# A change to a kernel

A Trainium2 kernel in Tile. Each change is traced through the code before it is run; then its result is given, and at the end why.

## The inputs

From the reference program:

~~~python
D_MODEL = 1024
BATCH = 1
SEQ = 256
DEPTH = 1
DEC_BATCH = 1
DEC_SEQ = 2048
PAST_LEN = 512
GRID_W = 64
EXPAND = 2
D_MIX = EXPAND * D_MODEL
D_SSD = D_MIX // 2
D_CONF = D_MIX - D_SSD
SSD_HEAD_DIM = 64
SSD_HEADS = D_SSD // SSD_HEAD_DIM
SSD_GROUPS = 2
HEADS_PER_GROUP = SSD_HEADS // SSD_GROUPS
D_STATE = 128
SSD_CONV_W = 5
SSD_CONV_CH = D_SSD + 2 * SSD_GROUPS * D_STATE
CHUNK = 128
N_DIR = 2
CONF_CONV_W = 31
EPS = 1e-6
I_Z = D_SSD
I_XBC = I_Z + SSD_CONV_CH
I_DT = I_XBC + N_DIR * SSD_HEADS
I_GA = I_DT + D_CONF
I_GB = I_GA + D_CONF
IN_COLS = I_GB + D_CONF
kernel_name = "hybrid_ssd_conformer_diffusion_step"
_drawn_inputs = setup_inputs
def setup_inputs(seed: int = 0) -> dict:
    key = jax.random.key(seed)
    ks = jax.random.split(key, 24)
    f32 = jnp.float32
    nrm = lambda k, shape, s: jax.random.normal(k, shape, f32) * s
    dt0 = jnp.exp(jax.random.uniform(ks[12], (DEPTH, N_DIR, SSD_HEADS), f32,
                                     np.log(1e-3).astype(np.float32), np.log(1e-1).astype(np.float32)))
    return {
        "x_prompt": nrm(ks[0], (BATCH, SEQ, D_MODEL), 1.0),
        "x_sample": nrm(ks[1], (DEC_BATCH, DEC_SEQ, D_MODEL), 1.0),
        "state_ssd": nrm(ks[2], (DEC_BATCH, DEPTH, N_DIR, SSD_HEADS, SSD_HEAD_DIM, D_STATE), 0.1),
        "c": nrm(ks[3], (DEC_BATCH, D_MODEL), 1.0),
        "c_ctx": nrm(ks[4], (D_MODEL,), 1.0),
        "w_mod": nrm(ks[5], (DEPTH, D_MODEL, 3 * D_MODEL), 0.2 * D_MODEL ** -0.5),
        "b_mod": nrm(ks[6], (DEPTH, 3 * D_MODEL), 0.02),
        "g_pre": 1.0 + nrm(ks[7], (DEPTH, D_MODEL), 0.1),
        "g_post": 1.0 + nrm(ks[8], (DEPTH, D_MODEL), 0.1),
        "w_in": nrm(ks[9], (DEPTH, D_MODEL, IN_COLS), D_MODEL ** -0.5),
        "ssd_conv_w": nrm(ks[10], (DEPTH, SSD_CONV_W, SSD_CONV_CH), SSD_CONV_W ** -0.5),
        "ssd_conv_b": nrm(ks[11], (DEPTH, SSD_CONV_CH), 0.01),
        "ssd_a_log": jnp.log(jax.random.uniform(ks[13], (DEPTH, N_DIR, SSD_HEADS), f32, 1.0, 16.0)),
        "ssd_dt_bias": dt0 + jnp.log(-jnp.expm1(-dt0)),
        "ssd_d": 1.0 + nrm(ks[14], (DEPTH, SSD_HEADS), 0.1),
        "ssd_norm_g": 1.0 + nrm(ks[15], (DEPTH, D_SSD), 0.1),
        "conf_conv_w": nrm(ks[16], (DEPTH, CONF_CONV_W, D_CONF), CONF_CONV_W ** -0.5),
        "conf_conv_b": nrm(ks[17], (DEPTH, D_CONF), 0.01),
        "conf_ln_g": 1.0 + nrm(ks[18], (DEPTH, D_CONF), 0.1),
        "conf_ln_b": nrm(ks[19], (DEPTH, D_CONF), 0.01),
        "w_out": nrm(ks[20], (DEPTH, D_MIX, D_MODEL), D_MIX ** -0.5),
    }
def setup_inputs(seed=0):
    import zlib
    import numpy as np
    out = dict(_drawn_inputs(seed))
    spreads = {}
    factors = {'state_ssd': 8.0,
     'g_post': 5.111,
     'ssd_conv_b': 3.146,
     'ssd_d': 7.882,
     'ssd_norm_g': 5.106,
     'conf_conv_b': 8.0,
     'conf_ln_g': 8.0,
     'conf_ln_b': 64.0}
    for name, (base, spread) in spreads.items():
        noise = np.random.default_rng([zlib.crc32(name.encode()), seed]).standard_normal(out[name].shape)
        drawn = base * np.exp(spread * noise) if base else spread * noise
        out[name] = __import__('jax').numpy.asarray(drawn.astype(out[name].dtype))
    for name, factor in factors.items():
        out[name] = (out[name] * factor).astype(out[name].dtype)
    return out
~~~

## The kernel

This version passes the check below. Parts that the changes do not touch are left out, as marked.

~~~python
from contextlib import ExitStack
import concourse.bass as bass
import concourse.tile as tile
from concourse import mybir
from concourse.masks import make_identity
from concourse._compat import with_exitstack
F32 = mybir.dt.float32
F32R = mybir.dt.float32r
BF16 = mybir.dt.bfloat16
AF = mybir.ActivationFunctionType
ALU = mybir.AluOpType
MUL, ADD, SUB, MAX, MIN = ALU.mult, ALU.add, ALU.subtract, ALU.max, ALU.min
PSUM = bass.MemoryType.PSUM
DRAM = bass.MemoryType.DRAM
P = 128
D = 1024
KT = D // P
NH = 16
HD = 64
NT = 18
NCTX = 2
LAT = 2048
EPS = 1e-6
HT = (10, 8)
TOK = (0, 256, 768, 1280, 1792)
BNS = (256, 512, 512, 512, 512)
ORDER = ((1, 2, 0), (3, 4))
SLOT = (0, 1, 2, 2, 1)
RAWO = (2, 260, 772, 130, 642)
NF = 3
PREP = 16
Z0, XBC0, DT0, GA0, GB0, GS0 = 0, 1024, 2560, 2592, 3616, 4640
WCOL = [c + j * 128 for c, n in ((XBC0, 12), (GA0, 8), (GB0, 8), (Z0, 8), (GS0, 8)) for j in range(n)]
NCT = 12
N1 = 1280
N2 = 1152
# ... lines 37 to 43 stand in the diff
    steps, x, y = [], 0, 0
    for _ in range(na + nb):
        if y * na >= x * nb and x < na or y >= nb:
            steps.append(a)
            x += 1
        else:
            steps.append(b)
            y += 1
    return steps
def take(gen, n):
    for _ in range(n):
        yield next(gen, None)
class InOrder:
    def __init__(self, tc, eng):
        self._tc, self._eng, self.on = tc, eng, False
    def here(self, name, *a, **k):
        return self._tc.keep_in_program_order(getattr(self._eng, name)(*a, **k))
    def __getattr__(self, name):
        f = getattr(self._eng, name)
        if not self.on:
            return f
        return lambda *a, **k: self._tc.keep_in_program_order(f(*a, **k))
@with_exitstack
# ... lines 67 to 74 stand in the diff
    def bank(tag, name):
        return psp.tile([P, 512], F32, tag=tag, name=name, bufs=3 if tag == "mm" else 5)
    def dram(name, shape):
        return drp.tile(shape, F32, tag=name, name=name)
    XB = [dram(f"xb{h}", [NCT * P, n]) for h, n in ((0, N1), (1, N2))]
    HALO = dram("halo", [NCT, P, 130])
    ZS = [dram(f"zs{h}", [D, HT[h] * P]) for h in range(2)]
    GL = [dram(f"gl{j}", [P, NT * P]) for j in range(KT)]
    GS = [dram(f"gs{h}", [D, HT[h] * P]) for h in range(2)]
    CV = dram("cv", [D, NT * P])
    YP = [dram(f"yp{i}", [P, D]) for i in range(NT)]
    ST = [dram(f"st{i}", [P, D]) for i in range(NT)]
    LT = [dram(f"lt{h}", [HT[h] * 32, P]) for h in range(2)]
    EL = [dram(f"el{h}", [HT[h] * 32, P]) for h in range(2)]
    GGD = dram("ggd", [2, D])
    WHD = [dram(f"whd{t}", [P, D]) for t in range(len(WCOL))]
    WLD = [dram(f"wld{t}", [P, D]) for t in range(len(WCOL))]
    def xb_slice(i, c0, n):
        h = 0 if i < 9 else 1
        off = i * P if i < 2 else (258 + (i - 2) * P if i < 9 else (i - 9) * P)
        return XB[h][c0 * P:(c0 + n) * P, off:off + P].rearrange("(c p) t -> p c t", p=P)
    def place(i):
        return (0, i) if i < HT[0] else (1, i - HT[0])
    def chan_slice(buf, i):
        h, il = place(i)
        return buf[h][:, il * P:(il + 1) * P].rearrange("(c p) t -> p c t", p=P)
# ... lines 101 to 107 stand in the diff
    DMA.dma_start(cv, cols)
    nhalf = const.tile([P, 1], F32, name="nhalf")
    G.memset(nhalf, -0.5)
    ones = const.tile([P, P], F32, name="ones")
    G.memset(ones, 1.0)
    eTb = const.tile([P, NT, NH], F32, name="eTb")
    S1 = const.tile([P, 2, KT], F32, name="S1")
    SH = const.tile([P, 2, KT], F32, name="SH")
    b3 = lambda t: t.rearrange("p (h c) -> p h c", c=HD)
    bh = lambda t: t.unsqueeze(2).to_broadcast([P, 8, HD])
    def rstd_of(pool, ms, name):
        r = pool.tile([P, 1], F32, tag="rstd", name=name, bufs=4)
        G.tensor_tensor(r, ms, nhalf, ALU.pow)
        return r
    def decay_rows(dst, i, d):
        h, il = place(i)
        r0 = il * 32 + d * NH
        for j in range(2):
            src = EL[h][r0:r0 + NH, :].rearrange("(q j) l -> j q l", j=2)[j]
            DMA.dma_start(dst[j * HD:(j + 1) * HD], src.partition_broadcast(HD))
    def state_out(d, Ssrc, out):
        for g in range(2):
            ps = bank("ss", f"so{d}{g}")
            for c in range(4):
                T.transpose(ps[:, c * P:(c + 1) * P], Ssrc[g][:, c * P:(c + 1) * P], ident)
            so = out(f"son{d}{g}")
            S.copy(so, ps)
            DMA.dma_start(new_state[d, g * 8:(g + 1) * 8].rearrange("(c h) p n -> (h p) c n", h=2),
                          so.rearrange("p (c n) -> p c n", n=P))
    def state_in(d, Sdst, st):
        DMA.dma_start(st, state0[d].rearrange("(c h) p n -> (h p) c n", h=2))
        for g in range(2):
            ps = bank("ss", f"si{d}{g}")
            for c in range(4):
                T.transpose(ps[:, c * P:(c + 1) * P], st[:, 4 * g + c, :], ident)
            S.copy(Sdst[g], ps)
    ph_h = ExitStack()
    wp = ph_h.enter_context(tc.tile_pool(name="wp", bufs=1, side="right"))
    evp = ph_h.enter_context(tc.tile_pool(name="evp", bufs=1, side="right"))
    ph_b = [ExitStack() for _ in range(3)]
    hps = [None] * 3
    for b in (2, 1, 0):
        hps[b] = ph_b[b].enter_context(tc.tile_pool(name=f"hp{b}", bufs=1, side="right"))
    ph_a = ExitStack()
    pa = ph_a.enter_context(tc.tile_pool(name="pa", bufs=1))
    ph_c = ExitStack()
    cp = ph_c.enter_context(tc.tile_pool(name="cp", bufs=1, side="right"))
    def ev(name):
        return evp.tile([P, 512], F32, tag="ev", name=name, bufs=3)
    def big(name):
        return cp.tile([P, D], F32, tag="x4", name=name, bufs=3)
    def slab(name):
# ... lines 160 to 166 stand in the diff
    cfb2 = pa.tile([P, 8], F32, name="cfb2")
# ... lines 168 to 174 stand in the diff
    WB = pa.tile([P, NT, 32], F32, name="WB")
    WS = pa.tile([P, NT, 32], F32, name="WS")
    Sf = [pa.tile([P, 512], F32, name=f"Sf{g}") for g in range(2)]
    csl = cv[:, C_C:C_C + 16].rearrange("p (a k) -> p a k", k=8)
    S.activation(sc, csl, AF.Tanh, scale=0.5)
    V.tensor_scalar(sc, sc, 0.5, 0.5, MUL, ADD)
    V.tensor_tensor(sc, sc, csl, MUL)
    xin = {}
    def load_x(b):
# ... lines 184 to 229 stand in the diff
        hh = hps[SLOT[b]].tile([P, KT, BN], F32R, tag="a", name=f"hh{b}")
        hl = hps[SLOT[b]].tile([P, KT, BN], F32R, tag="b", name=f"hl{b}")
        out[b] = (hh, hl)
        a = 1 if b == 0 else 0
        rs = []
        ts = {}
        def load_t(k):
# ... lines 237 to 259 stand in the diff
        pr = bank("ss", f"pr{b}")
        for t in range(nt):
            T.matmul(pr[:, t * P:(t + 1) * P], rs[t].to_broadcast([P, P]), ident, start=True, stop=True)
        def split(k):
# ... lines 264 to 279 stand in the diff
    def dt_block(b, hb):
        o, BN = TOK[b], BNS[b]
        nt = BN // P
        hh, hl = hb[b]
        pd = bank("ss", f"pd{b}")
        for k in range(KT):
            w = wdt[:, k * 64:k * 64 + P]
            T.matmul(pd[:, :BN], w, hh[:, k, :], start=(k == 0), stop=False)
            T.matmul(pd[:, :BN], w, hl[:, k, :], start=False, stop=(k == KT - 1))
            if k % 2:
                yield
        d4 = ev(f"d4_{b}")
        S.copy(d4[:, :BN], pd[:, :BN])
        yield
        yield
        pt = bank("ss", f"pdt{b}")
        for t in range(nt):
            T.transpose(pt[:, t * P:(t + 1) * P], d4[:, t * P:(t + 1) * P], ident)
        t0 = place(o // P)[1]
# ... lines 299 to 305 stand in the diff
        flat = lambda w: w.bitcast(F32).rearrange("p k n -> p (k n)")
        if half:
# ... lines 308 to 321 stand in the diff
        cs = [XBC0 + ct * P for ct in range(NCT)]
        for j in range(8):
            cs += [GB0 + j * P, GA0 + j * P]
        cs += [Z0 + j * P for j in range(8)] + [GS0 + j * P for j in range(8)]
        wcols += [(half, c) for c in cs]
    wq = []
    def next_w():
        while len(wq) < 3 and wcols:
            wq.append(load_w(*wcols.pop(0)))
        return wq.pop(0)
    def mm_cm(ps, w, h):
        wh, wl = w
        hh, hl = h
        BN = hh.shape[2]
        for k in range(KT):
            T.matmul(ps[:, :BN], wh[:, k, :], hh[:, k, :], start=(k == 0), stop=False)
            T.matmul(ps[:, :BN], wh[:, k, :], hl[:, k, :], start=False, stop=False)
            T.matmul(ps[:, :BN], wl[:, k, :], hh[:, k, :], start=False, stop=(k == KT - 1))
            yield
    def dt_post(half):
        n = HT[half]
        sl = slice(half * HT[0], half * HT[0] + n)
        tb = pa.tile([P, D], F32, tag="xT", name=f"dtb{half}", bufs=1)
        dt = pa.tile([P, 512], F32, tag="yo", name=f"dtv{half}", bufs=1)[:, 0:n * 32].rearrange("p (i h) -> p i h", h=32)
# ... lines 346 to 350 left out
        V.tensor_tensor(v, v, rw[:, 0:32].unsqueeze(1).to_broadcast([P, n, 32]), ADD)
        V.scalar_tensor_tensor(e, v, -1.0, v, MUL, MAX)
        S.activation(e, e, AF.Exp, scale=-1.0)
        yield
        V.tensor_scalar(s, e, 2.0, None, ADD)
# ... lines 356 to 359 left out
        for m in (13, 11, 9, 7, 5, 3):
            V.scalar_tensor_tensor(q, q, 1.0 / m, s2, ADD, MUL)
        V.scalar_tensor_tensor(q, q, 1.0, s, ADD, MUL)
        V.tensor_scalar(dt, v, 0.0, None, MAX)
        V.scalar_tensor_tensor(dt, q, 2.0, dt, MUL, ADD)
# ... lines 365 to 368 left out
        V.tensor_scalar(e, v, 20.0, 0.0, ADD, MIN)
        V.tensor_tensor(ld, ld, e, ADD)
        V.tensor_tensor(la, dt, nega.unsqueeze(1).to_broadcast([P, n, 32]), MUL)
        yield
        pc = bank("ss", f"pc{half}")
        pt = bank("ss", f"pt{half}")
        tri = pa.tile([P, 512], F32, tag="sb", name=f"tri{half}", bufs=1)[:, 0:2 * P].rearrange("p (d l) -> p d l", d=2)
        for d in range(2):
            sg = 1 - 2 * d
            G.affine_select(tri[:, d, :], ones, pattern=[[sg, P]], compare_op=ALU.is_ge, fill=0.0, base=0,
                            channel_multiplier=-sg)
        for d in range(2):
            mat = tri[:, d, :]
            T.matmul(pc[:, d * n * NH:(d + 1) * n * NH], mat, la[:, :, d * NH:(d + 1) * NH], start=True, stop=True)
        T.matmul(pt[:, 0:n * 32], ones, la, start=True, stop=True)
# ... lines 384 to 389 left out
        V.tensor_tensor(e, ld, tot, ADD)
# ... lines 391 to 395 left out
        for a in range(-(-n // 4)):
            w = min(4, n - 4 * a) * 32
            pl = bank("ss", f"pl{half}{a}")
            T.transpose(pl[:w, 0:P], lcf[:, a * P:a * P + w], ident)
            lr = ev(f"lr{half}{a}")
# ... lines 401 to 405 left out
    def xbc_unit(half, ct, hb, tails):
        w = next_w()
        raw = slab(f"raw{half}_{ct}")
        if half == 0:
            G.memset(raw[:, 0:2], 0.0)
            G.memset(raw[:, 258:260], 0.0)
        else:
            DMA.dma_start(raw[:, 0:130], HALO[ct])
            G.memset(raw[:, 1154:1156], 0.0)
        for b in ORDER[half]:
            ps = bank("mm", f"xp{half}_{ct}_{b}")
            yield from mm_cm(ps, w, hb[b])
            S.copy(raw[:, RAWO[b]:RAWO[b] + BNS[b]], ps[:, 0:BNS[b]])
        tails.append(conv5(half, ct, raw))
    def conv5(half, ct, raw):
        n = N1 if half == 0 else N2
        a = slab(f"cva{half}_{ct}")
        S.activation(a[:, :n], raw[:, 0:n], AF.Identity, bias=cwh[:, C_CONVB + ct:C_CONVB + ct + 1],
                     scale=cwh[:, ct * 5:ct * 5 + 1])
# ... lines 425 to 427 left out
        for t in range(1, 5):
            V.scalar_tensor_tensor(a[:, :n], raw[:, t:t + n], cwh[:, ct * 5 + t:ct * 5 + t + 1], a[:, :n], MUL, ADD)
# ... lines 430 to 432 left out
        V.scalar_tensor_tensor(a[:, :n], raw[:, :n], 1.0, a[:, :n], ADD, MUL)
        DMA.dma_start(XB[half][ct * P:(ct + 1) * P, :], a[:, :n])
        yield
    def xbc_phase(half, first, hb, prep, tails, dtp):
        def tail_step():
            if tails and next(tails[0], 0) == 0:
                tails.pop(0)
                if tails:
                    next(tails[0], 0)
        nb = len(ORDER[half])
        dts = []
        for b in range(nb):
            s = 0
            dts.append(dt_block(ORDER[half][b], hb))
            for u in first:
                for _ in range(8):
                    s += 1
                    if half == 0 and b == 0 and u is not first[-1]:
                        continue
                    next(u)
                    if b < nb - 1 and s * PREP // (8 * NF) > (s - 1) * PREP // (8 * NF):
                        next(prep[b], None)
                    if s > 10 and s % 2 and dts:
                        next(dts[0], None)
            if b < nb - 1:
                for _ in prep[b]:
                    pass
                for _ in dts.pop(0):
                    pass
        for u in first:
            next(u, None)
        tail_step()
        dtp = chain([dts.pop(0), dtp])
        m = 0
        for _ in chain(xbc_unit(half, ct, hb, tails) for ct in range(NF, NCT)):
# ... lines 468 to 470 left out
            if m % 8 == 4:
                next(dtp, None)
        while tails:
            tail_step()
            next(dtp, None)
        for _ in dtp:
            pass
    gl_done = set()
    def gab_unit(half, j, hb):
# ... lines 480 to 482 left out
        for b in ORDER[half]:
            BN, o = BNS[b], TOK[b]
# ... lines 485 to 494 left out
    def silu_unit(half, c0, dst, j, hb, order=None):
        w = next_w()
        for b in order or ORDER[half]:
            BN, o = BNS[b], TOK[b] - half * HT[0] * P
# ... lines 499 to 504 left out
    def gate_rows():
# ... lines 506 to 518 left out
        for a in range(2):
            for n in range(2):
                ps = bank("ss", f"gp{a}{n}")
                cs = slice(n * 512, (n + 1) * 512)
                T.matmul(ps[0:1, :], ones[:, 0:1], acc[a][:, cs], start=True, stop=True)
                o = big(f"gr{a}{n}")[0:1, :512]
                V.tensor_tensor(o, ps[0:1, :], br[0][:, cs], ADD)
# ... lines 526 to 528 left out
    def ctx_conv(j, tile):
        g = tile(f"cg{j}")
        G.memset(g[:, 0:15], 0.0)
        G.memset(g[:, 271:286], 0.0)
# ... lines 533 to 535 left out
        w0 = C_CONFW + j * CW
        V.here("tensor_scalar", acc, g[:, 0:256], cv[:, w0:w0 + 1], cfb2[:, j:j + 1], MUL, ADD)
        for t in range(1, CW):
            V.here("scalar_tensor_tensor", acc, g[:, t:t + 256], cv[:, w0 + t:w0 + t + 1], acc, MUL, ADD)
# ... lines 540 to 546 left out
    def lat_load(j, lp):
# ... lines 548 to 550 left out
        for a in range(4):
            rs = slice(a * 32, (a + 1) * 32)
            src = bass.AP(tensor=wconv.tensor, offset=(j * 4 + a) * 64 * 32, ap=[[32, 32], [1, 1024]])
            DMA.dma_start(kd[rs].rearrange("p r g -> p (r g)"), src)
            DMA.dma_start(x[rs], GL[j][:, 256:].rearrange("(g a) (r w) -> a r g w", a=4, w=64)[a])
    def lat_conv(j, lp, cbb, more):
        if j not in lat_in:
            lat_load(j, lp)
        kd, x = lat_in.pop(j)
        yield
        kt = lp.tile([P, 32, 32], F32, tag="kt", name=f"kt{j}", bufs=1)
        S.copy(kt[:, :, ::-1].rearrange("p g r -> p r g"), kd)
# ... lines 563 to 566 left out
        for h in range(2):
            ps = {a: bank("ss", f"cp{j}_{a}") for a in (2 * h, 2 * h + 1)}
            for q in range(8):
                for u in range(4):
                    for a in ps:
                        rs = slice(a * 32, (a + 1) * 32)
                        T.matmul(ps[a][u * 32:(u + 1) * 32, q * 64:(q + 1) * 64], kt[rs, u * 8 + q, :], x[rs, u * 8 + q, :],
                                 start=True, stop=True)
            yield
            for a in ps:
                V.scalar_tensor_tensor(vt[:, a::4, :], ps[a].rearrange("p (c w) -> p c w", w=64), 0.5,
                                       cbb[:, j, a::4].unsqueeze(2).to_broadcast([P, 8, 64]), MUL, ADD)
            yield
        for u in range(4):
            c0 = j * P + u * 32
            DMA.dma_start(CV[c0:c0 + 32, 256:].rearrange("c (r w) -> r c w", w=64), vt[u * 32:(u + 1) * 32])
    def pass_a(i):
        half, il = place(i)
        xT = pa.tile([P, 8, P], F32, tag="xT", name=f"xT{i}", bufs=1)
        DMA.dma_start(xT, xb_slice(i, 0, 8))
        bc = pa.tile([P, 4, P], F32, tag="bc", name=f"bc{i}", bufs=2)
        DMA.dma_start(bc, xb_slice(i, 8, 4))
        el = {}
        if i != 0:
            for g in range(2):
                el[g] = pa.tile([P, 4, P], F32, tag=f"el{g}", name=f"el{i}{g}", bufs=1)
        E = {}
        def load_lb(g, hq):
            for d in range(2):
                lb = pa.tile([P, 4, P], F32, tag=f"lb{d}", name=f"lb{i}{g}{hq}{d}", bufs=4)
                r0 = il * 32 + d * NH + g * 8 + hq * 4
                S.dma_start(lb.rearrange("p h l -> p (h l)"),
                              LT[half][r0:r0 + 4, :].rearrange("h l -> (h l)").partition_broadcast(P))
                E[g, hq, d] = lb
        def mask(g, hq):
            if i != 0:
                q = 2 * hq
                for j in range(2):
                    rs = slice(j * HD, (j + 1) * HD)
                    S.activation(el[g][rs, q:q + 2, :], E[g, hq, 0][rs, j::2, :], AF.Exp)
            for d in range(2):
                sg = 1 - 2 * d
                G.affine_select(E[g, hq, d], E[g, hq, d], pattern=[[0, 4], [sg, P]], compare_op=ALU.is_ge, fill=NEG,
                                base=0, channel_multiplier=-sg)
        def decay(g, hq):
            for d in range(2):
                lb = E[g, hq, d]
                c = d * NH + g * 8 + hq * 4
                for h in range(4):
                    S.activation(lb[:, h, :], lb[:, h, :], AF.Exp, bias=WB[:, i, c + h:c + h + 1])
        def mix(g, hq):
            a = E[g, hq, 0]
            V.tensor_tensor(a, a, E[g, hq, 1], ADD)
            V.tensor_tensor(a, a, cb[:, g, :].unsqueeze(1).to_broadcast([P, 4, P]), MUL)
        xt, px, py, pst, po = {}, {}, {}, {}, {}
        def x_in(g):
            px[g] = bank("ss", f"px{i}{g}")
            for c in range(4):
                T.transpose(px[g][:, c * P:(c + 1) * P], xT[:, 4 * g + c, :], ident)
        def x_out(g):
            xt[g] = pa.tile([P, 512], F32, tag="xt", name=f"xt{i}{g}", bufs=2)
            S.copy(xt[g], px[g])
        xw = {}
        def weigh(g, d):
            w = pa.tile([P, 512], F32, tag="xw", name=f"xw{i}{g}{d}", bufs=1)
            wh = pa.tile([P, 512], F32R, tag="xwh", name=f"xwh{i}{g}{d}", bufs=2)
            wl = pa.tile([P, 512], F32R, tag="xwl", name=f"xwl{i}{g}{d}", bufs=2)
            c = d * NH + g * 8
            V.tensor_tensor(b3(w), b3(xt[g]), bh(WS[:, i, c:c + 8]), MUL)
            S.copy(wh, w)
            V.tensor_tensor(wl, w, wh.bitcast(F32), SUB)
            xw[g, d] = wh, wl
        def diag(g, hq):
            if hq == 0:
                py[g] = bank("ss", f"py{i}{g}")
            for t in range(4):
                h = hq * 4 + t
                j, q = h % 2, h // 2
                T.matmul(py[g][j * HD:(j + 1) * HD, q * P:(q + 1) * P], xt[g][:, h * HD:(h + 1) * HD],
                         E[g, hq, 0][:, t, :], start=True, stop=True)
        def off(g):
            if i != 0:
                po[g] = bank("ss", f"po{i}{g}")
                for q in range(4):
                    T.matmul(po[g][:, q * P:(q + 1) * P], Sf[g][:, q * P:(q + 1) * P], bc[:, 2 + g, :],
                             start=True, stop=True)
        def state(g, d):
            pst[g, d] = bank("ss", f"pst{i}{g}{d}")
            wh, wl = xw[g, d]
            T.matmul(pst[g, d], bth[:, g, :], wh, start=True, stop=False)
            T.matmul(pst[g, d], bth[:, g, :], wl, start=False, stop=False)
            T.matmul(pst[g, d], btl[:, g, :], wh, start=False, stop=True)
        def carry(g):
            if i != 0:
                V.tensor_tensor(b3(Sf[g]), b3(Sf[g]), bh(eTf[:, i, g * 8:(g + 1) * 8]), MUL)
                w = pa.tile([P, 4, P], F32, tag="yo", name=f"yo{i}{g}", bufs=1)
                V.tensor_tensor(w, po[g].rearrange("p (q l) -> p q l", l=P), el[g], MUL)
                po[g] = w
                V.tensor_tensor(Sf[g], Sf[g], pst[g, 0], ADD)
            else:
                V.tensor_copy(Sf[g], pst[g, 0])
        def keep(g):
            sb = pa.tile([P, 512], F32, tag="sb", name=f"sb{i}{g}", bufs=1)
            S.copy(sb, pst[g, 1])
            DMA.dma_start(ST[i][:, g * 512:(g + 1) * 512], sb)
        yg = {}
# ... lines 673 to 679 stand in the diff
            if i != 0:
                V.tensor_tensor(y, y, po[g], ADD)
            DMA.dma_start(YP[i][:, g * 512:(g + 1) * 512], y.rearrange("p q l -> p (q l)"))
        yield
        load_lb(0, 0)
        yield
        pb = bank("ss", f"pb{i}")
        for g in range(2):
            T.transpose(pb[:, g * P:(g + 1) * P], bc[:, g, :], ident)
        for g in range(2):
            T.matmul(pb[:, (2 + g) * P:(3 + g) * P], bc[:, g, :], bc[:, 2 + g, :], start=True, stop=True)
        x_in(0)
        mask(0, 0)
        load_lb(0, 1)
        yield
        bth = pa.tile([P, 2, P], F32R, tag="bth", name=f"bth{i}", bufs=1)
        btl = pa.tile([P, 2, P], F32R, tag="btl", name=f"btl{i}", bufs=1)
        cb = pa.tile([P, 2, P], F32, tag="cb", name=f"cb{i}", bufs=1)
        pb3 = pb[:, 0:256].rearrange("p (g n) -> p g n", n=P)
        S.copy(bth, pb3)
        V.tensor_tensor(btl, pb3, bth.bitcast(F32), SUB)
        S.copy(cb, pb[:, 256:512].rearrange("p (g l) -> p g l", l=P))
# ... lines 702 to 747 left out
        if i == NCTX - 1:
            state_out(0, Sf, lambda n: pa.tile([P, 512], F32, tag="yo", name=n, bufs=1))
            state_in(0, Sf, big("sti0").rearrange("p (q n) -> p q n", n=P))
            yield
    def scan(tiles):
        gens = [pass_a(i) for i in tiles]
        live, t = [], 0
        while gens or live:
            if gens and t % 7 == 0:
                live.append(gens.pop(0))
            for g in list(live):
                if next(g, 0) == 0:
# ... lines 760 to 762 left out
    def interleave(blocks, side, n):
        done = 0
        total = len(side)
        for a, _ in enumerate(blocks):
            want = min(total, -(-total * (a + 1) // n))
            while done < want:
                next(side[done], None)
                done += 1
        while done < total:
            next(side[done], None)
            done += 1
    def chain(gens):
        for g in gens:
            yield from g
    def run(gen):
        for _ in gen:
            pass
    def post(half, nb):
# ... lines 781 to 811 stand in the diff
    V.tensor_copy(wd4[:, :, 0, :], wdr)
    V.tensor_tensor(wd4[:, :, 1, :], wdr, wd4[:, :, 0, :].bitcast(F32), SUB)
    xbc_phase(0, first, hb, [hprep(2, hb), hprep(0, hb)], tails, dt_post(0))
    extra = chain([gate_rows()] + [ctx_conv(j, big) for j in range(4)])
    interleave(post(0, 6), merge(scan(range(9)), 68, extra, 9 + 4 * 13), 90 * 8)
    last = [silu_unit(0, GS0, GS, j, hb, (2, 1, 0)) for j in (6, 7)]
    prep = hprep(3, hb)
    s = 0
    for b in range(3):
        for u in last:
            for _ in range(8):
                next(u)
                if b > 0:
                    s += 1
                    if s % 2 == 0:
                        next(prep, None)
    for u in last:
        run(u)
    run(prep)
    tails = []
    first = [xbc_unit(1, ct, hb, tails) for ct in range(NF)]
    xbc_phase(1, first, hb, [hprep(4, hb)], tails, dt_post(1))
# ... lines 834 to 838 left out
    for u in range(4):
        DMA.dma_start(cbb[u * 32:(u + 1) * 32],
                      conf_b.rearrange("(j u n) -> u j n", u=4, n=32)[u].partition_broadcast(32))
    blocks = post(1, 5)
    cg = lambda name: lp.tile([P, D], F32, tag="cg", name=name, bufs=2)
# ... lines 844 to 846 left out
    run(take(blocks, 24))
    interleave(take(blocks, 24), [sc_] * 4, 24)
    interleave(take(blocks, 344), merge(sc_, 63, extra, 8 * 6 + 4 * 13), 344)
    run(sc_)
    run(extra)
# ... lines 852 to 855 left out
    gap(wo1, 192)
    p0 = ph_1.enter_context(tc.tile_pool(name="p0", bufs=1))
    WH, WL = {}, {}
    wst = {}
    def wo_load(k, pool):
        WL[k] = pool.tile([P, D], F32R, name=f"wol{k}", tag=f"wol{k}")
        WH[k] = pool.tile([P, D], F32R, name=f"woh{k}", tag=f"woh{k}")
        if k < 9:
            wst[k] = p0.tile([P, D], F32, tag=("yh", "yl")[k % 2], name=f"wst{k}", bufs=2)
        else:
            tag = ("gg", "xr", "o", "o")[k % 4]
            wst[k] = p3.tile([P, D], F32, tag=tag, name=f"wst{k}", bufs=2 if tag == "o" else 1)
        DMA.dma_start(wst[k], w_out[k * P:(k + 1) * P, :])
    def wo_split(k):
        wl, wh, wr = WL[k], WH[k], wst.pop(k)
        if k < 8:
            g = cv[:, C_NORMG + k:C_NORMG + k + 1]
            S.activation(wh, wr, AF.Copy, scale=g)
            V.scalar_tensor_tensor(wl, wr, g, wh.bitcast(F32), MUL, SUB)
        else:
            S.copy(wh, wr)
            V.tensor_tensor(wl, wr, wh.bitcast(F32), SUB)
    y8 = lambda t: t.rearrange("p (q l) -> p q l", l=P)
    Sb = [p0.tile([P, 512], F32, name=f"Sb{g}") for g in range(2)]
    def sum8(out, t, v):
        V.tensor_tensor(t, v[:, 0:4, :], v[:, 4:8, :], ADD)
        V.tensor_tensor(t[:, 0:2, :], t[:, 0:2, :], t[:, 2:4, :], ADD)
        V.tensor_tensor(out, t[:, 0, :], t[:, 1, :], ADD)
        return out
    sl = {}
    def ssd_load(i):
        first = i == NCTX - 1
        t = sl[i] = {}
        if not first:
            t["ct"] = p1.tile([P, 2, P], F32, tag="ct", name=f"ct{i}", bufs=1)
            DMA.dma_start(t["ct"], xb_slice(i, 10, 2))
            t["el"] = p1.tile([P, 8, P], F32, tag="el", name=f"elb{i}", bufs=1)
            decay_rows(t["el"], i, 1)
# ... lines 894 to 897 left out
    def st_load(i):
        sl[i]["st"] = p1.tile([P, D], F32, tag="st", name=f"stl{i}", bufs=1)
        DMA.dma_start(sl[i]["st"], ST[i])
    def state_mm(i):
        if i != NCTX - 1:
            sl[i]["po"] = [bank("ss", f"qo{i}{g}") for g in range(2)]
            for g, po in enumerate(sl[i]["po"]):
                for q in range(4):
                    T.matmul(po[:, q * P:(q + 1) * P], Sb[g][:, q * P:(q + 1) * P], sl[i]["ct"][:, g, :],
                             start=True, stop=True)
    def state_decay(i, g):
        if i != NCTX - 1:
            for h in range(8):
                cs = slice(h * HD, (h + 1) * HD)
                S.activation(Sb[g][:, cs], Sb[g][:, cs], AF.Copy, scale=eTb[:, i, 8 * g + h:8 * g + h + 1])
    def state_add(i):
        for g in range(2):
# ... lines 915 to 917 left out
            else:
                V.tensor_tensor(Sb[g], Sb[g], sg, ADD)
    def y_state(i):
        if i != NCTX - 1:
            el, y = sl[i]["el"], sl[i]["y"]
            for g, po in enumerate(sl[i]["po"]):
                gs = slice(4 * g, 4 * g + 4)
                V.tensor_tensor(el[:, gs, :], el[:, gs, :], y8(po), MUL)
            V.tensor_tensor(y, y, el, ADD)
    def y_gate(i):
        y, z = sl[i]["y"], sl[i]["z"]
        V.tensor_tensor(y, y, z, MUL)
        S.activation(z, y, AF.Square)
# ... lines 931 to 934 left out
    rows8 = lambda t: t.unsqueeze(1).to_broadcast([P, 8, P])
    def ssd_scale(i, y, pb):
        V.tensor_tensor(y, y, rows8(pb[:, 0:P]), MUL)
    def norms(i, yz, nq):
        pm = bank("ss", f"pm{i}")
        src = [(c, e, t[1]) for c, e, t in ((0, 4.0 * EPS, yz), (1, EPS, nq)) if t]
        for c, e, t in src:
            T.matmul(pm[:, c:c + 1], t, ones[:, 0:1], start=True, stop=True)
        rs = []
        for c, e, t in src:
            ms = p1.tile([P, 1], F32, tag=f"ms{c}", name=f"yms{i}{c}", bufs=2)
            V.tensor_scalar(ms, pm[:, c:c + 1], 1.0 / D, e, MUL, ADD)
            rs.append((c, rstd_of(p1, ms, f"yr{i}{c}")))
        return rs
    def spread(i, rs):
        pb = bank("ss", f"pn{i}")
        for c, r in rs:
            T.matmul(pb[:, c * P:(c + 1) * P], r.to_broadcast([P, P]), ident, start=True, stop=True)
        return pb
    def hl(pool, tag, bufs, i, y):
        yh = pool.tile([P, 8, P], F32R, tag=tag + "h", name=f"{tag}h{i}", bufs=bufs)
        yl = pool.tile([P, 8, P], F32R, tag=tag + "l", name=f"{tag}l{i}", bufs=bufs)
        S.copy(yh, y)
# ... lines 958 to 965 left out
    p1 = ph_1.enter_context(tc.tile_pool(name="p1", bufs=1))
# ... lines 967 to 981 left out
        T.matmul(mean, ones, t, start=True, stop=True)
# ... lines 983 to 996 left out
    def conf_silu(n, v):
        for k in range(8):
            S.activation(v[:, k, :], n[:, k, :], AF.Silu, bias=cv[:, C_LNB + k:C_LNB + k + 1],
                         scale=cv[:, C_LNG + k:C_LNG + k + 1])
# ... lines 1001 to 1010 left out
    def finish_squares(i):
# ... lines 1012 to 1014 left out
        ms = p3.tile([P, 2], F32, tag="ms2", name=f"oms{i}", bufs=2)
# ... lines 1016 to 1018 left out
    def finish_power(i):
        x, o, ms = fin[i]
# ... lines 1021 to 1097 left out
    p3 = ph_1.enter_context(tc.tile_pool(name="p3", bufs=1))
# ... lines 1099 to 1105 left out
    V.on = S.on = T.on = True
# ... lines 1107 to 1154 left out
    for a, i in enumerate(order[1:], 1):
# ... lines 1156 to 1166 left out
        if nxt is not None:
            state_add(nxt)
            pb = spread(nxt, rs)
        if nx2 is not None:
# ... lines 1171 to 1174 left out
        if nx2 is not None:
            state_mm(nx2)
        if nxt is not None:
# ... lines 1178 to 1184 left out
        if nx2 is not None:
            mean = conf_mean(nx2, t)
        if nxt is not None:
# ... lines 1188 to 1192 left out
        if a + 2 == NT:
            state_out(1, Sb, lambda n: p1.tile([P, D], F32, tag="z", name=n, bufs=2)[:, 0:512])
        if nx2 is not None:
# ... lines 1196 to 1199 left out
        if nxt is not None:
            conf_gate(v, gs)
        if nx2 is not None:
# ... lines 1203 to 1207 left out
        if nx2 is not None:
# ... lines 1209 to 1224 left out
    V.on = S.on = T.on = False
    ph_1.close()
_SHAPES = [((NCTX * P, D), "float32"), ((LAT, D), "float32"), ((2, NH, HD, P), "float32")]
def kernel(**inputs):
    import numpy as np
    import concourse.bacc as _bacc
    from concourse.bass_utils import run_bass_kernel_spmd as _run
    a = {k: np.asarray(v) for k, v in inputs.items()}
    chan = lambda v, n: v.reshape(n, P).T
    cols = np.concatenate(
        [
            a["ssd_conv_w"][0].T.reshape(NCT, P, 5).transpose(1, 0, 2).reshape(P, NCT * 5),
            chan(a["ssd_conv_b"][0], NCT),
            chan(a["g_pre"][0], 8),
            chan(a["ssd_norm_g"][0], 8),
            chan(a["conf_ln_g"][0], 8),
            chan(a["conf_ln_b"][0], 8),
            a["conf_conv_w"][0].T.reshape(8, P, CW).transpose(1, 0, 2).reshape(P, 8 * CW),
            chan(a["conf_conv_b"][0], 8),
            chan(a["c"][0], 8),
# ... lines 1245 to 1250 stand in the diff
    wpad = np.zeros((D, 64), a["conf_conv_w"].dtype)
    wpad[:, 16:16 + CW] = a["conf_conv_w"][0].T
    wconv = wpad.reshape(8, 32, 4, 64).transpose(0, 2, 3, 1)
    xa = np.concatenate([a["x_prompt"][0], a["x_sample"][0]], axis=0)
    part = lambda c, n: a["w_in"][0][:, c:c + n].reshape(KT, P, n).transpose(1, 0, 2).reshape(P, KT * n)
    arrays = {
# ... lines 1257 to 1263 stand in the diff
        "bg_row": a["b_mod"][:, 2 * D:],
        "state0": a["state_ssd"][0, 0],
        "w_mod": a["w_mod"][0],
        "w_dt": part(DT0, 32),
        "w_in": np.concatenate([part(c, P) for c in WCOL], axis=0),
        "w_out": a["w_out"][0],
    }
    arrays = {f"in_{k}": np.ascontiguousarray(v) for k, v in arrays.items()}
    nc = _bacc.Bacc("TRN2", target_bir_lowering=False, num_devices=1, dynamic_dma_scratch_size=512)
    args = [nc.dram_tensor(k, v.shape, mybir.dt.from_np(v.dtype), kind="ExternalInput").ap() for k, v in arrays.items()]
    for i, (shape, dtype) in enumerate(_SHAPES):
        args.append(nc.dram_tensor(f"out_{i}", shape, mybir.dt.from_np(np.dtype(dtype)), kind="ExternalOutput").ap())
    with tile.TileContext(nc, schedule_with_timeline_sim=True) as tc:
        backbone_kernel(tc, *args)
    r = _run(nc, [arrays], core_ids=[0])
    o = [r.results[0][f"out_{i}"] for i in range(3)]
    return o[0].reshape(1, NCTX * P, D), o[1].reshape(1, LAT, D), o[2].reshape(1, 1, 2, NH, HD, P)
~~~

## The check

Each version is built for the chip and then run in the instruction-level simulator with its race detector on. The run must end, and the outputs must be finite and agree with the reference within bounds. A version can fail by a data race, a semaphore race, a deadlock, NaN or inf, wrong values, a read of memory that it has not written, or a refusal by the build. The simulator fills memory that was never written with NaN and refuses most reads of bytes that still belong to an earlier tile. Tile gives a tile its slot at its first write; tiles of one tag take their slots in the order in which the code first writes them, while other ready work may be reordered; a deadlock over slots is found when the kernel is built.

## Change 1, to the kernel above

~~~diff
--- before.py
+++ after.py
@@ -37,7 +37,7 @@
 CW = 31
 C_CONVW, C_CONVB, C_GPRE, C_NORMG, C_LNG, C_LNB = 0, 60, 72, 80, 88, 96
 C_CONFW, C_CONFB, C_C, C_BSH, C_BSC = 104, 352, 360, 376, 384
-NCOL = 392
+C_D, NCOL = 392, 400
 NEG = -1.0e30
 LN_FLOOR = 2.0611536181902037e-09
 def merge(a, na, b, nb):
@@ -67,8 +67,8 @@
 def backbone_kernel(ctx, tc, xa, xt_in, cols, rows, wconv, conf_b, gp_row, bg_row, state0, w_mod, w_dt, w_in, w_out,
                     y_ctx, y_lat, new_state):
     nc = tc.nc
-    G, DMA = nc.gpsimd, nc.sync
-    V, S, T = (InOrder(tc, e) for e in (nc.vector, nc.scalar, nc.tensor))
+    G = nc.gpsimd
+    V, S, T, DMA = (InOrder(tc, e) for e in (nc.vector, nc.scalar, nc.tensor, nc.sync))
     const = ctx.enter_context(tc.tile_pool(name="const", bufs=1))
     psp = ctx.enter_context(tc.tile_pool(name="psum", bufs=1, space=PSUM))
     drp = ctx.enter_context(tc.tile_pool(name="dram", bufs=1, space=DRAM))
@@ -101,7 +101,7 @@
     gaps = iter(range(9))
     def gap(pool, n):
         pool.tile([P, n // 4], F32, name=f"gap{next(gaps)}")
-    gap(const, 96)
+    gap(const, 64)
     ident = const.tile([P, P], F32, name="ident")
     make_identity(nc, ident)
     cv = const.tile([P, NCOL], F32, name="cv")
@@ -160,7 +160,6 @@
         return cp.tile([P, 1284], F32, tag="c5", name=name, bufs=5)
     sc = pa.tile([P, 2, 8], F32, name="sc")
     rw = pa.tile([P, 64], F32, name="rw")
-    dcol = pa.tile([P, 8], F32, name="dcol")
     nega = pa.tile([P, 32], F32, name="nega")
     cwh = pa.tile([P, 72], F32, name="cwh")
     V.tensor_scalar(cwh, cv[:, 0:72], 0.5, None, MUL)
@@ -168,7 +167,7 @@
     V.tensor_scalar(cfb2, cv[:, C_CONFB:C_CONFB + 8], 2.0, None, MUL)
     wdr = pa.tile([P, KT, 32], F32, name="wdr")
     eTf = pa.tile([P, NT, NH], F32, name="eTf")
-    gap(pa, 32)
+    gap(pa, 64)
     wdt = pa.tile([P, KT * 64 + 64], F32R, name="wdt")
     G.memset(wdt[:, KT * 64:].bitcast(F32), 0.0)
     DT = pa.tile([P, HT[0], 32], F32, name="DT")
@@ -184,46 +183,49 @@
         for i in range(TOK[b] // P, (TOK[b] + BNS[b]) // P):
             xin[i] = cp.tile([P, D], F32, tag="x4", name=f"xin{i}", bufs=3)
             DMA.dma_start(xin[i], xa[i * P:(i + 1) * P, :])
-    def modulation(h):
-        mp = bank("mm", f"mp{h}")
-        for k in range(KT):
-            if h == 1 and k in (4, 5):
-                wm = None
-                if k == 4:
-                    wm = pa.tile([P, 2, 512], F32, tag="xT", name=f"wm{h}_{k}", bufs=1)
-            elif h == 1 and k > 5:
-                wm = cp.tile([P, 2, 512], F32, tag="x4", name=f"wm{h}_{k}", bufs=3)
-            else:
-                w = 2 if h else 4
-                if k % w == 0:
-                    wms = hps[0 if h else 2].tile([P, w, 2, 512], F32, tag="ab"[k // w], name=f"wm{h}_{k}")
-                wm = wms[:, k % w]
-            src = w_mod[k * P:(k + 1) * P, 0:2 * D].rearrange("p (s c) -> p s c", s=2)[:, :, h * 512:(h + 1) * 512]
-            if wm is None:
-                wm = [pa.tile([P, 512], F32, tag=f"el{e}", name=f"wm{h}_{k}{e}", bufs=1) for e in range(2)]
-                for e in range(2):
-                    DMA.dma_start(wm[e], src[:, e])
-            else:
-                DMA.dma_start(wm, src)
-                wm = [wm[:, e] for e in range(2)]
-            for s in range(4):
-                T.matmul(mp[32 * s:32 * s + 2, 0:256], sc[:, :, k], wm[s // 2][:, s % 2 * 256:s % 2 * 256 + 256],
-                         start=(k == 0), stop=(k == KT - 1))
-            yield
+    wms, mps = {}, {}
+    def mod_load(h, k):
+        if h == 1 and k > 5:
+            t = cp.tile([P, 2, 512], F32, tag="x4", name=f"wm{h}_{k}", bufs=3)
+        elif h == 1 and k == 5:
+            t = None
+        elif h == 1 and k == 4:
+            t = pa.tile([P, 2, 512], F32, tag="xT", name=f"wm{h}_{k}", bufs=1)
+        else:
+            w = 2 if h else 4
+            if k % w == 0:
+                wms[h] = hps[0 if h else 2].tile([P, w, 2, 512], F32, tag="ab"[k // w], name=f"wm{h}_{k}")
+            t = wms[h][:, k % w]
+        src = w_mod[k * P:(k + 1) * P, 0:2 * D].rearrange("p (s c) -> p s c", s=2)[:, :, h * 512:(h + 1) * 512]
+        if t is None:
+            t = [pa.tile([P, 512], F32, tag=f"el{e}", name=f"wm{h}_{k}{e}", bufs=1) for e in range(2)]
+            for e in range(2):
+                DMA.dma_start(t[e], src[:, e])
+        else:
+            DMA.dma_start(t, src)
+            t = [t[:, e] for e in range(2)]
+        mps[h, k] = t
+    def mod_mm(h, k):
+        if k == 0:
+            mps[h] = bank("mm", f"mp{h}")
+        wm, mp = mps.pop((h, k)), mps[h]
+        for s in range(4):
+            T.matmul(mp[32 * s:32 * s + 2, 0:256], sc[:, :, k], wm[s // 2][:, s % 2 * 256:s % 2 * 256 + 256],
+                     start=(k == 0), stop=(k == KT - 1))
+    def mod_end(h):
+        mp = mps.pop(h)
         mc = bank("ss", f"mc{h}")
         mr = slab(f"mr{h}")
         for s in range(4):
-            (V.tensor_copy if s % 2 else S.copy)(mr[0:2, s * 256:(s + 1) * 256], mp[32 * s:32 * s + 2, 0:256])
-            for q in range(2):
-                c = 2 * s + q
-                T.transpose(mc[:, 2 * c:2 * c + 2], mr[0:2, c * P:(c + 1) * P], ident[0:2, 0:2])
+            (V.tensor_copy if h and s % 2 else S.copy)(mr[0:2, s * 256:(s + 1) * 256], mp[32 * s:32 * s + 2, 0:256])
+        for c in range(8):
+            T.transpose(mc[:, 2 * c:2 * c + 2], mr[0:2, c * P:(c + 1) * P], ident[0:2, 0:2])
         m = mc[:, 0:16].rearrange("p (s k a) -> p s a k", s=2, k=4)
         ks = slice(4 * h, 4 * h + 4)
         bc4 = lambda c: cv[:, c + 4 * h:c + 4 * h + 4].unsqueeze(1).to_broadcast([P, 2, 4])
         V.scalar_tensor_tensor(S1[:, :, ks], m[:, 1], 1.0, bc4(C_BSC), ADD, ADD)
         V.tensor_tensor(S1[:, :, ks], S1[:, :, ks], bc4(C_GPRE), MUL)
         V.tensor_tensor(SH[:, :, ks], m[:, 0], bc4(C_BSH), ADD)
-        yield
     def hprep(b, out):
         o, BN = TOK[b], BNS[b]
         nt = BN // P
@@ -237,23 +239,28 @@
             ts[k] = pa.tile([P, 512], F32, tag=f"lb{k % 2}", name=f"ht{b}_{k}", bufs=4)[:, :BN]
             DMA.dma_start(ts[k], xt_in[k * P:(k + 1) * P, o:o + BN])
         if b == 1:
-            pms = [bank("ss", f"pms{t}") for t in range(nt)]
             for k in range(KT):
                 load_t(k)
-                sq = ev(f"sq{k}")[:, :BN]
-                S.activation(sq, ts[k], AF.Square)
-                for t in range(nt):
-                    T.matmul(pms[t][:, 0:1], sq[:, t * P:(t + 1) * P], ones[:, 0:1], start=(k == 0), stop=(k == KT - 1))
+            yield
+            sq = ev("sq0")[:, :BN]
+            S.activation(sq, ts[0], AF.Square)
+            for k in range(1, KT):
+                s1 = ev(f"sq{k}")[:, :BN]
+                S.activation(s1, ts[k], AF.Square)
+                V.tensor_tensor(sq, sq, s1, ADD)
+            pms = bank("ss", "pms")
+            for t in range(nt):
+                T.matmul(pms[:, t:t + 1], sq[:, t * P:(t + 1) * P], ones[:, 0:1], start=True, stop=True)
         else:
             load_x(b)
         for t in range(nt):
             i = o // P + t
             ms = evp.tile([P, 1], F32, tag="ms", name=f"ms{i}", bufs=4)
             if b == 1:
-                V.tensor_scalar(ms, pms[t][:, 0:1], 1.0 / D, EPS, MUL, ADD)
+                V.tensor_scalar(ms, pms[:, t:t + 1], 1.0 / D, EPS, MUL, ADD)
             else:
                 xt = xin.pop(i)
-                S.activation(xt, xt, AF.Square, accum_out=ms)
+                S.here("activation", xt, xt, AF.Square, accum_out=ms)
                 V.tensor_scalar(ms, ms, 1.0 / D, EPS, MUL, ADD)
             rs.append(rstd_of(evp, ms, f"xr{i}"))
         yield
@@ -264,16 +271,25 @@
             t = ts.pop(k)
             S.copy(hh[:, k, :], t)
             V.tensor_tensor(hl[:, k, :], t, hh[:, k, :].bitcast(F32), SUB)
+        def scaled(k):
+            V.tensor_tensor(ts[k], ts[k], pr[:, :BN], MUL)
+        def modulated(k):
+            S.activation(ts[k], ts[k], AF.Identity, bias=SH[:, a, k:k + 1], scale=S1[:, a, k:k + 1])
+        if b == 1:
+            for k in range(KT):
+                scaled(k)
+            yield
+            for k in range(KT):
+                modulated(k)
+                split(k)
+                yield
+            return
         for k in range(KT):
-            if b != 1:
-                load_t(k)
-            t = ts[k]
-            V.tensor_tensor(t, t, pr[:, :BN], MUL)
-            S.activation(t, t, AF.Identity, bias=SH[:, a, k:k + 1], scale=S1[:, a, k:k + 1])
-            if k > 0 and not (b == 1 and k == 4):
+            load_t(k)
+            scaled(k)
+            modulated(k)
+            if k > 0:
                 split(k - 1)
-            if b == 1 and k == 3:
-                split(k)
             yield
         split(KT - 1)
         yield
@@ -299,7 +315,7 @@
         V.tensor_reduce(DT[:, t0:t0 + nt, :], pt[:, :BN].rearrange("p (t q h) -> p t h q", t=nt, q=4)[:, :, :, 0:2],
                         mybir.AxisListType.X, ADD)
         yield
-    def load_w(half, c0):
+    def load_w(half, c0, parts=False):
         t = WCOL.index(c0)
         wl = wp.tile([P, KT, P], F32R, tag="wl", name=f"wl{c0}_{half}", bufs=3)
         wh = wp.tile([P, KT, P], F32R, tag="wh", name=f"wh{c0}_{half}", bufs=3)
@@ -308,14 +324,22 @@
             DMA.dma_start(flat(wh), WHD[t])
             DMA.dma_start(flat(wl), WLD[t])
             return wh, wl
-        for u in range(2):
-            ks = slice(4 * u, 4 * u + 4)
+        def load(u):
             wr = wp.tile([P, 4, P], F32, tag="wr", name=f"wr{c0}_{u}", bufs=2)
             DMA.dma_start(wr.rearrange("p k n -> p (k n)"), w_in[t * P:(t + 1) * P, u * 512:(u + 1) * 512])
+            return wr
+        def split(u, wr):
+            ks = slice(4 * u, 4 * u + 4)
             S.copy(wh[:, ks, :], wr)
             V.tensor_tensor(wl[:, ks, :], wr, wh[:, ks, :].bitcast(F32), SUB)
-        DMA.dma_start(WHD[t], flat(wh))
-        DMA.dma_start(WLD[t], flat(wl))
+        def store():
+            DMA.dma_start(WHD[t], flat(wh))
+            DMA.dma_start(WLD[t], flat(wl))
+        if parts:
+            return (wh, wl), load, split, store
+        for u in range(2):
+            split(u, load(u))
+        store()
         return wh, wl
     wcols = []
     for half in range(2):
@@ -673,7 +697,7 @@
         def skip(g):
             yg[g] = pa.tile([P, 4, P], F32, tag="yg", name=f"yg{i}{g}", bufs=2)
             V.tensor_tensor(yg[g], xT[:, 4 * g:4 * g + 4, :],
-                            dcol[:, 4 * g:4 * g + 4].unsqueeze(2).to_broadcast([P, 4, P]), MUL)
+                            cv[:, C_D + 4 * g:C_D + 4 * g + 4].unsqueeze(2).to_broadcast([P, 4, P]), MUL)
         def close(g):
             y = yg[g]
             V.tensor_tensor(y, y, py[g].rearrange("p (q l) -> p q l", l=P), ADD)
@@ -781,31 +805,54 @@
         return chain([gab_unit(half, j, hb) for j in range(8)] + [silu_unit(half, Z0, ZS, j, hb) for j in range(8)]
                      + [silu_unit(half, GS0, GS, j, hb) for j in range(nb)])
     hb = {}
-    mod = modulation(1)
     prep = hprep(1, hb)
     tails = []
     first = [xbc_unit(0, ct, hb, tails) for ct in range(NF)]
+    w0, w1 = (load_w(*wcols.pop(0), parts=True) for _ in range(2))
+    wq += [w0[0], w1[0]]
+    V.on = S.on = T.on = DMA.on = True
     next(prep)
-    run(modulation(0))
+    for k in range(KT):
+        mod_load(0, k)
+    next(prep)
+    for k in range(KT):
+        mod_mm(0, k)
+        if k == 3:
+            next(prep)
+    r0, r1 = w0[1](0), w1[1](0)
+    for k in range(KT):
+        mod_load(1, k)
     DMA.dma_start(wdr.rearrange("p k n -> p (k n)"), w_dt)
-    for _ in range(4):
+    mod_end(0)
+    w0[2](0, r0)
+    next(prep)
+    next(first[0])
+    w1[2](0, r1)
+    next(first[1])
+    r0, r1 = w0[1](1), w1[1](1)
+    for k in range(3):
+        mod_mm(1, k)
+    for ks in ((3,), (4, 5), (6, 7)):
         next(prep)
-        next(mod)
-    next(mod)
-    for _ in range(4):
         next(first[0])
         next(first[1])
-        next(mod)
+        for k in ks:
+            mod_mm(1, k)
+    mod_end(1)
+    w0[2](1, r0)
     next(prep)
-    for _ in range(4):
-        next(prep, None)
+    next(first[0])
+    w1[2](1, r1)
+    next(first[1])
+    for _ in range(3):
+        next(prep)
         next(first[0])
         next(first[1])
+    w0[3]()
+    w1[3]()
+    V.on = S.on = T.on = DMA.on = False
     run(prep)
     DMA.dma_start(rw, rows[0:64].partition_broadcast(P))
-    for j in range(2):
-        DMA.dma_start(dcol[j * HD:(j + 1) * HD],
-                      rows[64:80].rearrange("(q j) -> j q", j=2)[j].partition_broadcast(HD))
     S.activation(nega, rw[:, 32:64], AF.Exp)
     V.tensor_scalar(nega, nega, -1.0, None, MUL)
     wd4 = wdt[:, 0:KT * 64].rearrange("p (k q n) -> p k q n", q=2, n=32)
@@ -1245,6 +1292,7 @@
             chan(a["c_ctx"], 8),
             chan(a["b_mod"][0, :D], 8),
             chan(a["b_mod"][0, D:2 * D], 8),
+            np.repeat(a["ssd_d"][0].reshape(8, 2).T, HD, axis=0),
         ],
         axis=1,
     )
@@ -1257,7 +1305,7 @@
         "xa": xa,
         "xt": xa.T,
         "cols": cols,
-        "rows": np.concatenate([a["ssd_dt_bias"][0].reshape(-1), a["ssd_a_log"][0].reshape(-1), a["ssd_d"][0]]),
+        "rows": np.concatenate([a["ssd_dt_bias"][0].reshape(-1), a["ssd_a_log"][0].reshape(-1)]),
         "wconv": wconv,
         "conf_b": a["conf_conv_b"][0],
         "gp_row": a["g_post"],
~~~

### Trace

1. The hunks, in diff order.
 - `C_D, NCOL = 392, 400`: eight more columns in `cols` and `cv`.
 - `DMA` becomes an `InOrder` wrapper on `nc.sync`.
 - `gap(const, 96)` becomes 64; `gap(pa, 32)` becomes 64; `dcol` goes.
 - `modulation` splits into `mod_load`, `mod_mm` and `mod_end` (tags a, b, x4, xT, el0, el1, c5; banks mm and ss).
 - `hprep(1)`: one `pms` bank, squares summed on VectorE, and `scaled`/`modulated`/`split` separated.
 - `load_w` gains `parts` (tags wl and wh bufs=3, wr bufs=2).
 - `skip` reads `cv[:, C_D...]`.
 - The opening schedule runs with `V.on = S.on = T.on = DMA.on = True`.
 - Host: `np.repeat` columns are added and `rows` is shortened to 64.

2. `cols`: the earlier offsets end at 376+8 and 384+8 = 392, and the added block is `reshape(8, 2).T`, giving [2,8], repeated 64 times on axis 0 to [128,8]. Partition j*64+p, column q holds d[2q+j], which is what `dcol` got from `"(q j) -> j q"`. `DMA.dma_start(cv, cols)` writes it before any read. The remaining printed read of `rows` takes 0:64. This closes.

3. Space: `const` loses 8 columns of gap (32 B) and `cv` gains 32 B. In `pa`, `gap(pa, 64)` is 16 columns against 8, so +32 B, and `dcol` gives back 32 B. Net zero before padding.

4. `hprep(1)` yield count. Yields: after the loads, after the rstd step, after `scaled`, then one per k. Calls of `next(prep)`: one before `mod_load(0)`, one after it, one at k == 3, one after `mod_end(0)`, three in the loop, one after `mod_end(1)`, three at the end. That is 3 + 8 = 11, matching 3 + 8 yields. `modulated(0..3)` follow `mod_end(0)` and need `S1`/`SH` columns 0:4; `modulated(4)` follows `mod_end(1)`. Values arrive in time.

5. `ts` tiles: lb0 and lb1 with bufs=4 hold 8 tiles for k = 0..7, all resident. `ev` bufs=3: `sq0` stays, and each `s1` needs one further slot, released by the VectorE add that precedes later needs. No block here. `pms[:, t:t+1]` gets disjoint columns with start and stop each; four single-matmul groups in one bank do not accumulate, and the Trainium skill's PSUM page says a `first_mm` clears bits and not data, so columns written earlier survive.

6. Does `mod_mm` for h=1 fit? `mps[1]` takes an mm bank, and `mps[0]` is drained by `mod_end(0)` before it. First units 0 and 1 take the other two. Three mm banks, three users. `mod_end` copies `mp` at partition offsets 32s, as the removed code did.

7. Weight columns for the first units: `w0, w1 = (load_w(*wcols.pop(0), parts=True) ...)` only creates tiles wh0, wl0, wh1, wl1; nothing is written. `wq` now holds two entries.
 First writes follow: `w0[2](0, r0)` does `S.copy(wh[:, 0:4, :], wr)`, so wh0 and wl0 take slot 1 of three.

8. Next is `next(first[0])`. It enters `xbc_unit`, whose first line is `w = next_w()`. In `next_w`, `while len(wq) < 3 and wcols` sees length 2, so `load_w` runs in its plain form for ct 2. That writes wh2 and wl2 (slot 2) with pinned `S.copy` and `V.tensor_tensor`, and pinned DMAs. `wq.pop(0)` returns w0 and length is 2 again.
 Its two wr tiles: r0's slot is free after `w0[2](0, r0)`, while r1 is still unread. With a free-pool allocation both ct 2 halves can pass through r0's slot in turn. This does not stop by itself.

9. `w1[2](0, r1)` then writes wh1 and wl1: slot 3. All three slots of both tags are now held.

10. `next(first[1])` calls `next_w` again. Length is 2 (w1 and ct 2), so `load_w` runs for ct 3. Its `split(0, load(0))` emits `S.copy(wh[:, 0:4, :], wr)` into a fourth wh tile, and the same for wl on VectorE. Can a slot be free at that point? Holders:
 - wh0 is read by `mm_cm` in `first[0]` for every b in `ORDER[0]` = (1, 2, 0). Only k = 0 of block 1 has been emitted; k = 1..7 and blocks 2 and 0 come later, the last inside `xbc_phase`.
 - wh1 has no matmul emitted yet, and its u = 1 half is unwritten.
 - wh2 belongs to `first[2]`, which starts in `xbc_phase`.
 A tile is released after all its accessors, so none is free.

11. Could the ct 3 copy simply be delayed, as in the earlier version? There `S` and `V` were unpinned in this stretch, so the scheduler could place ct 3's split after ct 0's last matmul. Now `S.on` and `V.on` are True, and `__getattr__` wraps each call in `keep_in_program_order`. The ct 3 copy therefore stands before every later pinned ScalarE instruction: `modulated(1)` and its `S.copy(hh[:, 1, :], t)`, and `w0[2](1, r0)`, which fills wh0's second half.

12. The cycle: ct 3's `S.copy` waits for a wh slot; the release of wh0 waits for `first[0]`'s matmul at k = 1, which reads `hh[:, 1, :]`; that is written by a ScalarE copy pinned behind ct 3's copy. Releasing wh1 needs `first[1]` k = 1, with the same dependency. wh2 needs `first[2]` on block 1, which reads all of hh1. No slot choice breaks it. VectorE has the same cycle on wl with `hl`. `V.on = S.on = T.on = DMA.on = False` comes only after both tails, too late to unpin these.

13. The other places: `wms` keeps h=0 in hps[2] and h=1 in hps[0], whose block loads (b=2 and b=0) come after `mod_mm`. el0/el1 and xT precede `pass_a`. The `DMA` wrapper keeps the same method name. No earlier build refusal shows in printed lines.

14. Forecast: the fourth weight tile is demanded under pinned order while three slots are held by tiles whose last readers depend on later pinned work. This holds on every schedule and is met when the build allocates slots, before any value is computed. A deadlock over slots is expected.

Verdict before the run: it deadlocks (chance of passing: 4 in 100).

### Result

The version deadlocked.

~~~text
DeadlockException: Deadlock detected!
Tile xin7_622 (needed by I-623, InstDMACopy from kernel.py::185) is waiting for a slot of tag 'x4' of pool 'cp' (bufs=3); all of that tag's slots are held by wm1_6_402, wm1_7_404, xin6_620.
Tile ht2_1_675 (needed by I-676, InstDMACopy from kernel.py::240) is waiting for a slot of tag 'lb1' of pool 'pa' (bufs=4); all of that tag's slots are held by ht1_1_272, ht1_3_276, ht1_5_280, ht1_7_284.
Tile ht2_2_684 (needed by I-685, InstDMACopy from kernel.py::240) is waiting for a slot of tag 'lb0' of pool 'pa' (bufs=4); all of that tag's slots are held by ht1_2_274, ht1_4_278, ht1_6_282, ht2_0_661.
Tile xp0_2_1_614 (needed by I-615, InstMatmult from kernel.py::361) is waiting for a slot of tag 'mm' of pool 'psum' (bufs=3); all of that tag's slots are held by mp1_473, xp0_0_1_444, xp0_1_1_465.
Tile wh1408_0_451 (needed by I-454, InstTensorCopy from kernel.py::65) is waiting for a slot of tag 'wh' of pool 'wp' (bufs=3); all of that tag's slots are held by wh1024_0_265, wh1152_0_267, wh1280_0_430.
If the tiles on a line above must be live at the same time, raise bufs= for their tag or give some of them another tag.
  line 1324, in kernel: with tile.TileContext(nc, schedule_with_timeline_sim=True) as tc:
~~~

## Trying a fix

Steps 8 to 12 found this. `wh1408_0_451` is the ct 3 tile; `wh1024_0_265`, `wh1152_0_267` and `wh1280_0_430` are ct 0, 1 and 2. The x4, lb0, lb1 and mm lines follow from the stall. A repair must keep ct 3's load out of the pinned stretch.

~~~diff
--- before.py
+++ after.py
@@ -351,5 +351,5 @@
     wq = []
     def next_w():
-        while len(wq) < 3 and wcols:
+        while len(wq) < (2 if V.on else 3) and wcols:
             wq.append(load_w(*wcols.pop(0)))
         return wq.pop(0)
~~~

With `V.on` True, `first[0]` loads nothing, and `first[1]` loads ct 2 into the third slot after both first wr tiles are used. `first[2]` starts unpinned, loads ct 3 and ct 4, and leaves the queue of the earlier version. The mm tag then needs three banks, `mp1` being drained before `xp0_2_1`. What remains is a second fault in the pinned opening that the deadlock hid; none shows in the printed lines. Chance of passing: 79 in 100.

The patched version deadlocked.

~~~text
DeadlockException: Deadlock detected!
Tile xin9_626 (needed by I-627, InstDMACopy from kernel.py::185) is waiting for a slot of tag 'x4' of pool 'cp' (bufs=3); all of that tag's slots are held by xin6_620, xin7_622, xin8_624.
Tile wr1536_0_601 (needed by I-602, InstDMACopy from kernel.py::329) is waiting for a slot of tag 'wr' of pool 'wp' (bufs=2); all of that tag's slots are held by wr1408_0_589, wr1408_1_593.
Tile wh1408_0_588 (needed by I-591, InstTensorCopy from kernel.py::333) is waiting for a slot of tag 'wh' of pool 'wp' (bufs=3); all of that tag's slots are held by wh1024_0_265, wh1152_0_267, wh1280_0_439.
Tile ht0_0_777 (needed by I-778, InstDMACopy from kernel.py::240) is waiting for a slot of tag 'lb0' of pool 'pa' (bufs=4); all of that tag's slots are held by ht2_0_661, ht2_2_684, ht2_4_713, ht2_6_725.
[cut]
~~~

### A second try, on top of the first

The first fault is gone: no mm line is left, the even `ht1` tiles have left lb0, and `wh1408` is now requested at 588, in `first[2]`, unpinned. A fault it hid shows. `xin6_620`, `xin7_622` and `xin8_624` keep x4 full because their Squares in `hprep(2)` have not run. Change 1 made these `S.here("activation", ...)`. The opening's pinned work seems finished, so the stall implies that `here` also waits for earlier unpinned ScalarE work, including ct 3's `S.copy`, I-591. That copy needs a wh slot from ct 0, 1 or 2, whose matmuls on blocks 2 and 0 need `hprep(2)` and `hprep(0)`, hence the Squares: a cycle. xin9, wr1536 and ht0_0 wait behind it. The message is cut. A repair must let the Squares pass that copy; the former plain call does so for every block.

~~~diff
--- before.py
+++ after.py
@@ -261,5 +261,5 @@
             else:
                 xt = xin.pop(i)
-                S.here("activation", xt, xt, AF.Square, accum_out=ms)
+                S.activation(xt, xt, AF.Square, accum_out=ms)
                 V.tensor_scalar(ms, ms, 1.0 / D, EPS, MUL, ADD)
             rs.append(rstd_of(evp, ms, f"xr{i}"))
~~~

The Squares of `hprep(2)`, `hprep(0)`, `hprep(3)` and `hprep(4)` run with `S.on` False and may again pass the waiting ct 3 copy, as in the version that passed. xin6 then frees its slot, block 2 and then block 0 are prepared, and ct 0's last matmul frees wh. The true dependencies stay tracked and no tile is added. The remaining risk is a fault beyond this point or in the cut lines. Chance of passing: 84 in 100.

The patched version passed the check.

The run confirms both hunks together in the simulator; the patched version was not run on a chip. It cures the slot cycles. The `next_w` hunk, run alone, removed the first and left the second; the Square hunk was never run alone. The two hunks give up the fixed place of the Squares outside block 1, and move ct 2's load from `first[0]` to `first[1]`. The first try placed the remaining risk in the pinned opening. The second fault lay after the opening, in `hprep(2)`, and its line `S.here("activation", xt, xt, AF.Square, accum_out=ms)` was printed. The second try's "no mm line is left" holds only for the lines shown, since that message is cut.

## Why change 1 failed

The rule for the first fault comes from the code: program-order pinning plus `bufs=3`. A pinned first write may not need a slot when the last reader of the tile in every slot of the tag depends on work that the pinning keeps behind that write. Before change 1 the fourth load also fell here, but with `on` False, so its split could be ordered later.

The runs add a second rule. An instruction kept with `here` while `on` is False can also be held behind earlier ScalarE work that is not pinned. The body of `keep_in_program_order` is not printed, so this is inferred from the second deadlock; it is borne out by the pass once the Squares were plain calls. Prefetched weight splits stand before those Squares in the code and wait for slots that only later blocks free. The plain `S.activation` protected these lines before the change.

On a chip. The build stops while the instructions are being ordered, so no program exists and nothing reaches a chip.

The trace in hindsight. Steps 8 to 12 decided the first fault, and they hold: two entries in `wq`, one load per `next_w` call, ct 3 as the fourth weight tile against three slots, and a pinned copy ahead of `hh[:, 1, :]`.

Recounted: 11 `next(prep)` calls against 3 + 8 yields (step 4), and three users of three `mm` banks (step 6), which the first message names as `mp1`, `xp0_0_1` and `xp0_1_1`. That `wh1152_0`, whose first write is pinned behind both of ct 2's copies, holds a slot, and that no `wr` tile is reported waiting there, bears out step 8's free-pool assumption about the two `wr` slots. Step 12's matching cycle on `wl` is not reported by name.

The trace missed the changed line behind the second deadlock: the Square in `hprep` for blocks other than 1, which became `S.here`. Step 1 does not list it. It is a second fault of change 1, hidden by the first. The patched version undoes that line and bounds the prefetch, and keeps the rest of the change.

To carry over. When a stretch of instructions is pinned to program order, count the tiles of each tag that prefetch helpers called inside it will write, and check that each such write can get a slot whose last reader does not depend on later pinned work of the writing engine. Check each single pinned instruction too: a write that waits for a slot may stand before it, unpinned, and need its result.
